# A change to a kernel

A Trainium2 kernel in raw Bass. Each change is traced through the code before it is run; then its result is given, and at the end why.

## The inputs

From the reference program:

~~~python
D_MODEL = 1024
BATCH = 1
SEQ = 128
DEPTH = 2
DEC_BATCH = 1
DEC_SEQ = 512
PAST_LEN = 128
GRID_W = 64
HEAD_DIM = 64
ROPE_BASE = 10000.0
Q_BLOCK = 128
NORM_EPS = 1e-6
NEG_INF = -1e30
DA_HEADS = 4
DA_QK = 32
DA_V = 2 * DA_QK
NA_HEADS = 4
NA_WIN_R = 8
NA_WIN_C = 16
NA_QCOLS = 16
NA_KCOLS = 2 * NA_WIN_C
SW_HEADS = 4
SW_KV_HEADS = 2
SW_WINDOW = 128
SW_BLOCK = SW_WINDOW
MLA_HEADS = 4
MLA_Q_RANK = 256
MLA_KV_RANK = 128
MLA_NOPE = 64
MLA_ROPE = 32
MLA_V = 64
N_BRANCH = 4
BRANCH_WIDTH = D_MODEL // 4
N_EXPERTS = 16
EC_CAPACITY = 2
D_EXPERT = 1024
IN_SIZES = (
    DA_HEADS * 2 * DA_QK, DA_HEADS * 2 * DA_QK, DA_HEADS * DA_V,
    NA_HEADS * HEAD_DIM, NA_HEADS * HEAD_DIM, NA_HEADS * HEAD_DIM,
    SW_HEADS * HEAD_DIM, SW_KV_HEADS * HEAD_DIM, SW_KV_HEADS * HEAD_DIM,
    MLA_Q_RANK, MLA_KV_RANK, MLA_ROPE,
)
IN_DIM = sum(IN_SIZES)
kernel_name = "hybrid_diffusion_prefix_step"
~~~

The reference program's inputs, by name, type and shape:

~~~text
x_prompt: float32 [1, 128, 1024]
x_sample: float32 [1, 512, 1024]
cache_diff_k: float32 [1, 2, 128, 4, 64]
cache_diff_v: float32 [1, 2, 128, 4, 64]
cache_na_k: float32 [1, 2, 128, 4, 64]
cache_na_v: float32 [1, 2, 128, 4, 64]
cache_swa_k: float32 [1, 2, 128, 2, 64]
cache_swa_v: float32 [1, 2, 128, 2, 64]
cache_mla_ckv: float32 [1, 2, 128, 128]
cache_mla_kpe: float32 [1, 2, 128, 32]
c: float32 [1, 1024]
c_ctx: float32 [1024]
w_mod: float32 [2, 1024, 6144]
b_mod: float32 [2, 6144]
g_norm1: float32 [2, 1024]
g_norm2: float32 [2, 1024]
w_in: float32 [2, 1024, 2464]
da_lambda: float32 [2, 4, 32]
da_subln: float32 [2, 64]
na_rpb: float32 [2, 4, 15, 31]
sw_sink: float32 [2, 4]
mla_q_norm: float32 [2, 256]
mla_w_uq: float32 [2, 256, 384]
mla_kv_norm: float32 [2, 128]
mla_w_ukv: float32 [2, 128, 512]
w_gate: float32 [2, 1024, 4096]
w_branch: float32 [2, 4, 256, 1024]
w_out: float32 [2, 1024, 1024]
w_router: float32 [2, 1024, 16]
w_e_gate: float32 [2, 16, 1024, 1024]
w_e_up: float32 [2, 16, 1024, 1024]
w_e_down: float32 [2, 16, 1024, 1024]
g_final: float32 [1024]
~~~

## The kernel

This version passes the check below. Parts that the changes do not touch are left out, as marked.

~~~python
import math
from contextlib import ExitStack
import numpy as np
import concourse.bass as bass
from concourse import mybir
F32 = mybir.dt.float32
F32R = mybir.dt.float32r
U32 = mybir.dt.uint32
ALU = mybir.AluOpType
ACT = mybir.ActivationFunctionType
AX = mybir.AxisListType
D, L, P = 1024, 2, 128
NS, NP = 512, 128
T = (NS + NP) // P
TS = NS // P
KD = D // P
GRID_W, HEADS, HD, DQK = 64, 4, 64, 32
NOPE, ROPE_D = 64, 32
DM_ = NOPE + ROPE_D
# ... lines 20 to 26 left out
NW = 512
KC = 2
NQ = KD // KC
RING = 8
HIGH = 4
RING_E = 16
HIGH_E = 8
SLOT_E = [8, 9, 10, 11, 12, 0, 1, 2, 3, 4, 5, 6, 7, 13, 14, 15]
FIRST = [(0, 0), (0, 1), (0, 2), (0, 3), (0, 4), (0, 5), (1, 1), (1, 4)]
N_FIRST = len(FIRST)
GAINS = [q for q, (_, s) in enumerate(FIRST) if s in (1, 4)]
# ... lines 38 to 43 stand in the diff
N_GATE = 8
CH_DENSE = 6 * NQ + (NQ + 1) * N_GATE + 2 * NQ
CH_EXP = 6 * NQ
CH_GATE0 = 2 * NQ
LOOPED = NE // 2 - 1
CH_LAYER = CH_DENSE + NE * CH_EXP
N_CHUNKS = CH_MOD + L * CH_LAYER
W_IN = {"D": (2048, 416), "Aq": (0, 256), "Akv": (256, 512), "Bq": (768, 256), "Bkv": (1024, 512), "C": (1536, 512)}
GATES = [("D", 0), ("D", 1), ("A", 0), ("A", 1), ("B", 0), ("B", 1), ("C", 0), ("C", 1)]
# ... lines 53 to 60 left out
def plan_units():
    units, passes = [], 0
    for bi, (br, b) in enumerate(BLOCKS):
# ... lines 64 to 66 left out
        for hh, m in order:
# ... lines 68 to 70 left out
            elif br == "C":
# ... lines 72 to 77 left out
            elif br == "A":
# ... lines 79 to 90 left out
SCALE = {"A": DQK ** -0.5, "B": HD ** -0.5, "C": HD ** -0.5, "D": DM_ ** -0.5}
# ... lines 92 to 97 left out
def segments(u):
# ... lines 99 to 102 left out
    for k0, n in runs:
        a, w = k0 * P, n * P
        while w:
            s = min(w, NW - col % NW)
# ... lines 107 to 111 left out
def plan_steps():
    at = [[[], [], []] for _ in range(N_UNIT + 2)]
    def spread(items, s0, s1):
        weight = [W_IN[pc[1]][1] if pc[0] == "W" else NW for _, pc, _, _ in items]
# ... lines 116 to 140 left out
def plan_uses():
    order = [x for name in ("D", "Aq", "Akv") for x in parts(("W", name))] + [("prep", 0, g) for g in range(4)]
    order += [x for step in AT for slot in step for x in slot] + TAIL
    use, freed, full, at, before, last, open_at = {}, {}, {}, {}, {}, [None, None], None
# ... lines 145 to 169 left out
    for i, x in enumerate(seq):
        if x[2] == T - 1:
            c = CHUNK0[x[1]] + x[3] + HIGH
# ... lines 173 to 182 left out
def width_of(g):
# ... lines 184 to 188 left out
    return NW
def plan_ring():
    slot, fills, free, hslot, hfree = [], [], [], [], []
    count, last, hlast = [0] * RING_E, [None] * RING_E, [None] * HIGH_E
    for g in range(N_CHUNKS):
        e = (g - CH_MOD) % CH_LAYER - CH_DENSE if g >= CH_MOD else -1
        a, h = (SLOT_E[e % RING_E], e % HIGH_E) if e >= 0 else (g % RING, g % HIGH)
# ... lines 196 to 218 left out
def hybrid_step(nc, x_prompt, x_sample, cache_diff_k, cache_diff_v, cache_na_k, cache_na_v, cache_swa_k,
# ... lines 220 to 226 left out
    with ctx:
# ... lines 228 to 234 left out
        rpb_dram = nc.dram_tensor("rpb_padded", (L, HEADS * 15, 127), F32, kind="Internal").ap()
# ... lines 236 to 238 left out
        sb("ring_mem", [P, RING * KC * NW])
        att_at = nc.sbuf_base
        att = sb("att", [P, 9952])
        ring = nc.alloc_sbuf_tensor_at("ring", [P, RING_E, KC, NW], F32, offset=(ring_at + 31) // 32 * 32)
        low = over("low", [P, RING_E, KC, NW], ring_at, 0)
        high_at = nc.sbuf_base
        sb("high_mem", [P, HIGH * KC * NW])
        high = over("high", [P, HIGH_E, KC, NW], high_at, 0)
        hT = [sb("hT_high", [P, KD, T * P], F32R), sb("hT_low", [P, KD, T * P], F32R)]
        U_at = nc.sbuf_base
        U = sb("U", [P, 7680])
# ... lines 250 to 257 left out
        xn = att[:, 5120:7168].rearrange("p (b n) -> p b n", b=2)
        sq = att[:, 7168:8192]
# ... lines 260 to 282 left out
        mergedT = hT
# ... lines 284 to 290 left out
        sig = rows(sigr, 0, NW)
# ... lines 292 to 315 left out
        modrow = U[0:5, 2048:4096].rearrange("p (b n) -> p b n", b=2)
        modsum = U[0:2, 4096:6144].rearrange("p (b n) -> p b n", b=2)
        g_row = U[0:2, 6144:7168]
        pair_sum = sb("pair_sum", [5, 2])
# ... lines 320 to 325 left out
        ss, eps, sd, rstd = st[:, 0:5], st[:, 5:6], st[:, 10:15], st[:, 15:20]
# ... lines 327 to 339 left out
        def bank(i, a=0, b=NW):
            return ps[i // 2][:, NW * (i % 2) + a:NW * (i % 2) + b]
# ... lines 342 to 344 left out
        high_done, low_dve = sem("high_done"), sem("low_dve")
# ... lines 346 to 354 left out
        eps_set, sq_done = sem("eps_set"), sem("sq_done")
        gain_in = [sem(f"gain_in{i}") for i in range(2)]
        sum_ready = sem("sum_ready")
        x_in = [sem(f"x_in{i}") for i in range(T)]
        sd_ready, xn_ready = sem("sd_ready"), sem("xn_ready")
        norm_tr, norm_high, norm_low = sem("norm_tr"), sem("norm_high"), sem("norm_low")
# ... lines 361 to 381 left out
        wo_full, wo_half, x_new = sem("wo_full"), sem("wo_half"), sem("x_new")
# ... lines 383 to 393 left out
        y_ready, y_out, added = sem("y_ready"), sem("y_out"), sem("added")
        pe_held, pool_held = sem("pe_held"), sem("pool_held")
        dve_step, pool_step = sem("dve_step"), sem("pool_step")
        N_CONST = 6
        N_SMALL = 17
        N_ADD = 6 * T
        BUF = 2
        def tok_in(l, m):
# ... lines 402 to 407 stand in the diff
            return 16 * ((3 if m % 2 == 0 else 2) * l + m // 2 + 1)
        def w_chunk(w, n0, width, kq):
            return w.rearrange("(k p) n -> p k n", p=P)[:, kq * KC:(kq + 1) * KC, n0:n0 + width]
        def three(out, lhs, rhs_high, rhs_low, start, stop):
            nc.tensor.matmul(out, lhs[0], rhs_high, start=start, stop=False)
            nc.tensor.matmul(out, lhs[0], rhs_low, start=False, stop=False)
            return nc.tensor.matmul(out, lhs[1], rhs_high, start=False, stop=stop)
        def bank_use(r, a=0, b=NW):
# ... lines 416 to 438 left out
        def _(sp):
# ... lines 440 to 446 left out
            def fill(g, src, width=NW):
                if SLOT_FREE[g] is not None:
                    sp.wait_ge(ring_used, SLOT_FREE[g])
                sp.dma_start(ring[:, SLOT[g], :, 0:width], src).then_inc(ring_full[SLOT[g]], 16)
# ... lines 451 to 466 left out
            for l in range(L):
# ... lines 468 to 485 left out
                for dst, src in small:
                    sp.dma_start(dst, src).then_inc(small_in, 16)
                for dst, src in [
# ... lines 489 to 497 left out
                ]:
                    sp.dma_start(dst, src).then_inc(small_in, 16)
                n = 0
                def dense(w, n0, width=NW, chunks=NQ):
# ... lines 502 to 506 left out
                for kind, i in STREAM:
# ... lines 508 to 513 left out
                    elif kind == "G":
                        dense(w_gate[l], BR_NO[GATES[i][0]] * D + GATES[i][1] * NW)
                    else:
                        dense(w_branch[l, BR_NO[GATES[i][0]]], GATES[i][1] * NW, chunks=1)
                for j in range(2):
                    dense(w_out[l], j * NW)
                g0 = chunk_no(l, CH_DENSE)
                def matrix(w, n, g, i=None):
                    for k in range(KD):
                        src = w[l].rearrange("e (k p) n -> p e k n", p=P)[:, bass.ds(n, 1), k:k + 1, :]
                        if i is not None:
                            sp.wait_ge(ring_used, i * (2 * CH_EXP) + SLOT_FREE[g + k])
                        elif SLOT_FREE[g + k] is not None:
# ... lines 527 to 529 left out
                        if i is None and SLOT[g + k] == 13:
                            sp.wait_ge(x_new, T * (l + 1))
                            sp.wait_ge(xn_ready, T * (2 * l + 2))
                            for j in range(4):
                                later_fill(GAP_FIRST[l] * KD + j)
                            sp.wait_ge(norm_tr, 2 * T * (2 * l + 2))
                            for b in range(2):
                                sp.wait_ge(xn_out[b], xn_store(l, 4 - b))
                        sp.dma_start(ring[:, SLOT[g + k], :, :].rearrange("p h n -> p (h n)"),
                                     src.rearrange("p e k n -> p (e k n)")).then_inc(ring_full[SLOT[g + k]], 16)
# ... lines 540 to 558 left out
        @block.tensor
        def _(pe):
            mm, tr = nc.tensor.matmul, nc.tensor.transpose
            def split_done(g, i=None):
                pe.wait_ge(low_dve, g + 1 if i is None else i * (2 * CH_EXP) + (g + 1))
            def turn4(dst, src, done):
                for k in range(4):
                    ins = tr(dst(k), src(k), ident[:, :])
                ins.then_inc(done, 1)
# ... lines 568 to 579 stand in the diff
                            mm(bank(b)[0:2, :], csT[:, k, 0:2], low[:, g % RING, h, :], start=False, stop=False, skip_group_check=True)
                        ins = mm(bank(b)[0:4, :], csT[:, k, :], high[:, g % HIGH, h, :], start=(k == 0), stop=(k == KD - 1))
# ... lines 582 to 601 stand in the diff
                    n, k = n0 + j // KD, j % KD
                    c = n * KD + k
                    if k == 0:
                        pe.wait_ge(later_b[n % 2], 16 * (n // 2 + 1))
                        for h in range(2):
                            mm(bank(LATER_BANKS[n][h])[0:2, :], ones[b_at[n]:b_at[n] + 1, :], box[n][b_at[n]:b_at[n] + 1, h * NW:(h + 1) * NW],
                               start=True, stop=False)
                    pe.wait_ge(later_full[LATER_SLOT[c]], 16 * LATER_FILLS[c])
                    for h in range(2):
                        ins = mm(bank(LATER_BANKS[n][h])[0:2, :], csf[:, k, :], later_slot[LATER_SLOT[c]][:, h * NW:(h + 1) * NW],
                                 start=False, stop=(k == KD - 1))
# ... lines 613 to 627 stand in the diff
                    pe.wait_ge(xe_ready, 2 * NE * l)
                def bank_free(r):
                    if BEFORE[r] is not None:
                        by, n = FREED[BEFORE[r]]
                        if by == "act":
                            pe.wait_ge(tile_act, N_USE["act"] * l + n)
                        else:
                            pe.wait_ge(tile_dve, N_USE["dve"] * l + n)
                def dense(pc, m, kq):
# ... lines 637 to 644 left out
                    left = oT if kind == "B" else hT
# ... lines 646 to 652 left out
                    elif kk == n - 1:
                        ins.then_inc(tile_full, 1)
                def dense_tile(pc, m):
                    for kq in range(NQ):
                        dense(pc, m, kq)
                def ct(m):
                    if m < T:
                        pe.wait_ge(cn_ready, T * l + m + 1)
                        pe.wait_ge(kpe_ready, TS * l + min(m + 1, TS))
                    else:
# ... lines 663 to 668 stand in the diff
                        for k in range(2):
                            tr(bank(b, k * P, (k + 1) * P), uD[:, m, k * P:(k + 1) * P], ident[:, :])
                    tr(bank(b, 3 * P, 4 * P)[0:DM_, :], uD[:, m, 320:416] if m < T else c_kpe, ident[:, :]).then_inc(ct_tr, 1)
                def qm(m):
                    pe.wait_ge(ct_ev, 6 * l + m + 1)
                    if m >= 2:
                        pe.wait_ge(qm_ready, T * l + m - 1)
# ... lines 676 to 687 stand in the diff
                    dense_tile(("W", "Aq"), m)
                for m in range(T):
                    ct(m)
                    if m == T - 1:
                        ct(T)
                    if m:
                        qm(m - 1)
                    dense_tile(("W", "Akv"), m)
                qm(T - 1)
                pe.wait_ge(ct_ev, 6 * l + 6)
                for kb in range(6):
                    ins = mm(bank(kb // 2, 256 * (kb % 2), 256 * (kb % 2) + 256), ckvT[:, kb * P:(kb + 1) * P],
# ... lines 700 to 702 left out
                def prep(bi, g):
# ... lines 704 to 721 left out
                    elif br == "D":
                        a, e = (0, 512) if g == 2 else (512, 768)
                        ins = mm(bank_use(r, 0, e - a)[0:NOPE, :], w_ukv[:, 128 * b:128 * b + NOPE], ckvT[:, a:e], start=True, stop=True)
# ... lines 725 to 728 left out
                def scores(ui):
# ... lines 730 to 741 left out
                    for i, (col, a, w) in enumerate(runs):
                        for (r0, rn), p in maps:
                            ins = mm(ps[p % 2][:, col:col + w], qT[r0:r0 + rn, b, un["m"] * P:(un["m"] + 1) * P],
# ... lines 745 to 747 left out
                def turn(ui):
# ... lines 749 to 758 left out
                    for i in range(len(un["kb"])):
                        dst = bank(4, i * P, (i + 1) * P) if i < 4 else bank(6, 0, P)
                        ins = tr(dst, prob[:, un["passes"][0] % 4, i * P:(i + 1) * P], ident[:, :])
                    ins.then_inc(t_full, 1)
                def values(ui):
# ... lines 764 to 768 left out
                    for i, kb in enumerate(un["kb"]):
                        ins = mm(bank(6, P, P + HD), probT[:, ui % 2, i * P:(i + 1) * P], v_src(un, kb),
# ... lines 771 to 783 left out
                def between(work):
                    for what, *x in work:
                        if what == "dense":
                            dense(*x)
                        elif what == "prep":
                            prep(*x)
                        elif what == "oT":
# ... lines 791 to 804 left out
                for m in range(T):
# ... lines 806 to 808 left out
                    for half in range(2):
                        turn4(lambda k: bank(2 * (m % 2) + half, k * P, (k + 1) * P),
                              lambda k: merged[:, m, (4 * half + k) * P:(4 * half + k + 1) * P], mt_tr)
                def w_out_tile(half, m):
# ... lines 813 to 815 left out
                    if r >= 4 + T:
                        pe.wait_ge(x_new, T * l + r - 3 - T)
                    elif r >= 4:
# ... lines 819 to 824 left out
                            kk = kq * KC + k
                            ins = three(bank(4 + r % 4), [t[:, kk, m * P:(m + 1) * P] for t in mergedT],
                                        high[:, HSLOT[g], k, :], low[:, SLOT[g], k, :], kk == 0, kk == KD - 1)
                        if m == T - 1:
                            ins.then_inc(ring_used, 1)
                    if m < T - 1:
                        ins.then_inc(wo_full, 1)
                for m in range(T):
                    w_out_tile(0, m)
# ... lines 834 to 840 stand in the diff
                pe.wait_ge(wr_ready, l + 1)
                for m in range(T):
                    pe.wait_ge(norm_low, 2 * (T * q2 + m + 1))
                    for k in range(KD):
                        ins = three(bank(6 + m % 2, 0, P)[0:NE, :], [t[:, k, :] for t in w_r2], hT[0][:, k, m * P:(m + 1) * P],
# ... lines 846 to 852 stand in the diff
                part = GAP_PARTS[l]
                later_chunks(l, 0, part[0], GAP_FIRST[l])
                pe.wait_ge(aff_ready, l + 1)
                for m in range(T):
                    ins = tr(bank(1 + m // 4, (m % 4) * P, (m % 4 + 1) * P)[0:NE, :], lg[:, m, :], ident[:, :])
                ins.then_inc(affT_tr, 1)
                later_chunks(l, part[0], part[1], GAP_FIRST[l])
                pe.wait_ge(top_ready, l + 1)
                tr(bank(3, 0, NE)[0:CAP, :], top_v[:, :], ident[0:NE, 0:NE])
# ... lines 862 to 927 left out
        def _(act):
# ... lines 929 to 939 left out
            def high_part(dst, src, done):
                return A(dst, src.rearrange("p (k n) -> p k n", k=4), ACT.Copy).then_inc(done, 1)
            act.wait_ge(const_in, 16 * N_CONST)
            for g in range(2):
                A(csf[:, :, g], cT[:, g, :], ACT.Silu).then_inc(cs_ready, 1)
            act.wait_ge(cs_ready, 2)
            A(csT[:, :, 0:2], csf[:, :, :], ACT.Copy).then_inc(cs_ready, 1)
            def mod_evac(q):
                act.wait_ge(ring_used, KD * (q + 1))
                if q >= 2:
                    act.wait_ge(mod_sum, q - 1)
# ... lines 951 to 961 stand in the diff
                if n:
                    act.wait_ge(later_out, 16 * n)
# ... lines 964 to 988 stand in the diff
                    wait_full(act, l, r)
                    if kind == "W":
                        w = W_IN[name][1]
                        if name == "C" and m == 0:
                            act.wait_ge(kv_out["A"], 32 * (l + 1))
                        A({"D": uD, "Aq": qA, "Akv": kvA, "Bq": qB, "Bkv": kvB, "C": uC}[name][:, m, :], bank_use(r, 0, w),
                          ACT.Copy).then_inc(tile_act, 1)
                    else:
# ... lines 997 to 999 left out
                        elif j > 2:
                            act.wait_ge(g_add, N_ADD * l + (j - 3) * T + m + 1)
                        A(sig[:, m, :], bank_use(r), ACT.Tanh, scale=0.5).then_inc(tile_act, 1)
                def dense(pc, m, kq):
                    if pc[0] != "B" and kq == NQ - 1:
                        tile_out(pc, m)
                    if m == T - 1:
                        split_high(chunk_no(l, CHUNK0[pc] + kq + HIGH))
                def dense_tile(pc, m):
                    for kq in range(NQ):
                        dense(pc, m, kq)
                def ct_out(m):
                    act.wait_ge(ct_tr, 6 * l + m + 1)
                    b = m % 4
                    at = (m + 1) * P if m < T else 0
                    if m < T:
                        A(cqT[:, :, m * P:(m + 1) * P], bank(b, 0, 2 * P).rearrange("p (k n) -> p k n", k=2), ACT.Copy)
                    A(ckvT[:, at:at + P], bank(b, 2 * P, 3 * P), ACT.Copy)
# ... lines 1018 to 1030 stand in the diff
                        for b in range(2):
                            act.wait_ge(mod_out[b], 16 * (N_FIRST // 2))
                    if m:
                        dense_tile(("W", "D"), m - 1)
                dense_tile(("W", "D"), T - 1)
                for m in range(T):
                    dense_tile(("W", "Aq"), m)
                    if m == 1:
                        act.wait_ge(c_var, l + 1)
                        A(r10, v10, ACT.Sqrt).then_inc(c_sd, 1)
# ... lines 1041 to 1050 left out
                def prep_out(bi, g):
# ... lines 1052 to 1059 left out
                    elif br == "C":
# ... lines 1061 to 1071 left out
                def between(work):
                    for what, *x in work:
                        if what == "dense":
                            dense(*x)
                        elif what == "prep":
                            prep_out(*x)
                        elif what == "oT":
                            turn_o_high(*x)
                        elif x[0] == 2:
                            act.wait_ge(on_var, l + 1)
                            A(r20, v20, ACT.Sqrt).then_inc(on_sd, 1)
                for g in range(4):
                    prep_out(0, g)
                for ui in range(N_UNIT + 2):
                    if ui < N_UNIT:
                        un = UNITS[ui]
                        w = len(un["kb"]) * P
                        for p in un["passes"]:
# ... lines 1090 to 1092 left out
                            A(prob[:, p % 4, 0:w], ps[p % 2][:, 0:w], ACT.Exp, bias=negm[:, p % 8:p % 8 + 1],
                              scale=SCALE[un["br"]], accum_out=sm[:, p % 8:p % 8 + 1]).then_inc(p_ready, 1)
                        if un["br"] == "C":
                            p, h = un["passes"][0], un["head"]
                            A(es[:, ui % 4:ui % 4 + 1], sink_b[:, h:h + 1], ACT.Exp, bias=negm[:, p % 8:p % 8 + 1],
                              scale=SCALE["C"]).then_inc(es_ready, 1)
# ... lines 1099 to 1109 left out
                for m in range(T):
                    for half in range(2):
                        act.wait_ge(mt_tr, 2 * (T * l + m) + half + 1)
                        A(mergedT[0][:, 4 * half:4 * half + 4, m * P:(m + 1) * P],
                          bank(2 * (m % 2) + half).rearrange("p (k n) -> p k n", k=4), ACT.Identity, scale=0.5).then_inc(mt_high, 1)
                act.wait_ge(wr_in, 16 * (l + 1))
                A(w_r2[0][:, :, :], w_r, ACT.Copy).then_inc(wr_high, 1)
                for c in range(CH_OUT, CH_OUT + NQ):
                    split_high(chunk_no(l, c) + HIGH)
# ... lines 1119 to 1121 left out
                for m in range(2):
                    rms(q2, m)
                for m in range(T):
                    if m + 2 < T:
                        rms(q2, m + 2)
                    norm_highs(q2, m)
# ... lines 1128 to 1131 left out
                for c in range(CH_OUT + NQ, CH_DENSE):
                    split_high(chunk_no(l, c) + HIGH)
# ... lines 1134 to 1136 left out
                def rows_high(b, turned):
                    for half in range(2):
                        act.wait_ge(xe_tr, turned + (half + 1))
                        high_part(xeT[0][:, b, 4 * half:4 * half + 4, :], bank(6 + half, 0, 4 * CAP), xe_high)
# ... lines 1141 to 1144 left out
                def hid_high(dst, n_exp):
                    for half in range(2):
                        act.wait_ge(hid_tr, n_exp * 2 + (half + 1))
                        high_part(dst[:, 4 * half:4 * half + 4, :], bank(6 + half, 0, 4 * CAP), hidT_high)
# ... lines 1149 to 1160 left out
                def last_two(i):
                    n_exp = i * 2 + NE * l
                    for j in range(10 * NQ):
# ... lines 1164 to 1175 left out
                        elif l + 1 < L and j < 8 * NQ + HIGH:
                            split_high(chunk_no(l + 1, j - 8 * NQ))
                act.wait_ge(lg_full, l + 1)
                for j in range(HIGH, HIGH_E):
# ... lines 1180 to 1191 left out
            for m in range(T):
                rms(2 * L, m)
        @block.vector
        def _(dve):
# ... lines 1196 to 1201 left out
            def split_low(g):
                dve.wait_ge(high_done, g + 1)
                w = width_of(g)
                V.tensor_tensor(low[:, SLOT[g], :, 0:w], ring[:, SLOT[g], :, 0:w], high[:, HSLOT[g], :, 0:w].bitcast(F32),
                                ALU.subtract).then_inc(low_dve, 1)
            def low_part(dst, src, top, done):
                V.tensor_tensor(dst, src.rearrange("p (k n) -> p k n", k=4), top.bitcast(F32), ALU.subtract).then_inc(done, 1)
# ... lines 1209 to 1223 left out
            V.memset(eps, EPS).then_inc(eps_set, 1)
# ... lines 1225 to 1227 left out
            V.tensor_tensor(pair_sum[:, :], ident[0:5, 0:2], ident[0:5, 2:4], ALU.add).then_inc(pair_ready, 1)
            dve.wait_ge(pair_ready, 1)
            V.tensor_scalar(pair_sum[:, :], pair_sum[:, :], ident[0:5, 4:5], None, ALU.add).then_inc(pair_ready, 1)
            dve.wait_ge(cs_ready, 3)
            V.tensor_tensor(csT[:, :, 2:4], csf[:, :, :], csT[:, :, 0:2].bitcast(F32), ALU.subtract).then_inc(cs_ready, 1)
            def mod_copy(q):
                dve.wait_ge(mod_sum, q + 1)
                if q >= 2:
                    dve.wait_ge(mod_out[q % 2], 16 * (q // 2))
# ... lines 1237 to 1257 stand in the diff
                dve.wait_ge(sd_ready, t + 1)
                then(V.reciprocal(rstd[:, m:m + 1], sd[:, m:m + 1]))
                if m >= 2 and not last:
                    dve.wait_ge(norm_tr, 2 * (t - 1))
                    if q % 2:
                        dve.wait_ge(xn_out[m % 2], xn_store(q // 2, m) - 16)
                if last:
                    if m >= 2:
                        dve.wait_ge(y_done[m % 2], 16 * (m // 2))
                    V.scalar_tensor_tensor(out=xn[:, m % 2, :], in0=xt[:, m, :], scalar=rstd[:, m:m + 1], in1=gfin_b,
                                           op0=ALU.mult, op1=ALU.mult).then_inc(xn_ready, 1)
                else:
                    g = 1 if m < TS else 0
                    if m in (0, TS):
                        dve.wait_ge(gain_in[1 - g], 32 * (q + 1))
# ... lines 1273 to 1292 stand in the diff
                lows(("W", "Aq"))
                dve.wait_ge(small_in, 16 * N_SMALL * (l + 1))
                for m in range(T):
                    dve.wait_ge(tile_act, N_USE["act"] * l + count_of("dense", ("W", "D"), m))
                    then(V.tensor_tensor_reduce(sqs[:, :], uD[:, m, 0:QR], uD[:, m, 0:QR], 1.0, 0.0, ALU.mult, ALU.add, s10[:, 2 * m:2 * m + 1]))
                    then(V.tensor_tensor_reduce(sqs[:, 0:KVR], uD[:, m, QR:384], uD[:, m, QR:384], 1.0, 0.0, ALU.mult, ALU.add, s10[:, 2 * m + 1:2 * m + 2]))
                then(V.tensor_scalar(v10[:, 0:10:2], s10[:, 0:10:2], 1.0 / QR, EPS, ALU.mult, ALU.add))
                V.tensor_scalar(v10[:, 1:10:2], s10[:, 1:10:2], 1.0 / KVR, EPS, ALU.mult, ALU.add).then_inc(c_var, 1)
                for m in range(TS):
# ... lines 1302 to 1320 left out
                for m in range(T):
# ... lines 1322 to 1324 left out
                    src = bank(4 + 2 * (m % 2), 0, HEADS * DM_)
                    dst = uD[:, m, 0:HEADS * DM_]
                    if m == T - 1:
                        V.tensor_copy(dst, src).then_inc(qm_ready, 1)
                        continue
                    then(V.tensor_copy(dst, src))
                    X = dst.rearrange("p (h n) -> p h n", h=HEADS)[:, :, NOPE:DM_].rearrange("p h (a j q) -> p h a j q", a=2, j=2)
# ... lines 1332 to 1346 left out
                def gate_mul(j, m):
# ... lines 1348 to 1350 left out
                    dst = merged[:, m, j % 2 * NW:(j % 2 + 1) * NW] if j < 2 else sig[:, m, :]
                    V.scalar_tensor_tensor(out=dst, in0=sig[:, m, :], scalar=1.0, in1=bank_use(r),
# ... lines 1353 to 1377 left out
                def between(work):
                    for what, *x in work:
                        if what == "dense":
# ... lines 1381 to 1383 left out
                            for c in LOWS_AFTER.get(("dense", pc, m, kq), []):
                                split_low(chunk_no(l, c))
                        elif what == "oT":
                            turn_o_low(*x)
                        elif what == "on":
# ... lines 1389 to 1442 left out
                for c in LOWS_END:
                    split_low(chunk_no(l, c))
                for m in range(T):
                    for half in range(2):
                        ks = slice(4 * half, 4 * half + 4)
                        dve.wait_ge(mt_high, 2 * (T * l + m) + half + 1)
                        V.scalar_tensor_tensor(out=mergedT[1][:, ks, m * P:(m + 1) * P],
                                               in0=bank(2 * (m % 2) + half).rearrange("p (k n) -> p k n", k=4), scalar=0.5,
                                               in1=mergedT[0][:, ks, m * P:(m + 1) * P].bitcast(F32),
# ... lines 1452 to 1454 left out
                def residual(half, m, g):
                    cols = slice(half * NW, (half + 1) * NW)
# ... lines 1457 to 1460 left out
                    dve.wait_ge(x_in[m], 16 * (q2 + 1))
                    then(V.tensor_tensor(wo_tmp, bank(4 + (T * half + m) % 4), gate1_b[:, 1 if m < TS else 0, cols], ALU.mult))
                    ins = V.tensor_tensor(xt2[:, m, cols], xt2[:, m, cols], wo_tmp, ALU.add)
                    if half:
                        ins.then_inc(x_new, 1)
                        dve.wait_ge(x_new, T * l + m + 1)
                    else:
                        ins.then_inc(wo_half, 1)
                        dve.wait_ge(wo_half, T * l + m + 1)
                dve.wait_ge(gate1_in, 32 * (l + 1))
                for m in range(T):
                    residual(0, m, chunk_no(l, CH_OUT + NQ - 1))
                for c in range(CH_OUT, CH_OUT + NQ):
                    split_low(chunk_no(l, c) + HIGH)
                for m in range(T + 2):
                    if m < T:
# ... lines 1477 to 1483 stand in the diff
                z = bank(4, 0, T * NE).rearrange("p (m e) -> p m e", m=T)
                col = lambda i: lgs[:, i, :].rearrange("p (m o) -> p m o", o=1).broadcast_to([P, T, NE])
                then(V.tensor_reduce(lgs[:, 0, :], z, AX.X, ALU.max))
                V.tensor_tensor(lg[:, :, :], z, col(0), ALU.subtract).then_inc(lg_sub, 1)
                dve.wait_ge(lg_exp, l + 1)
                then(V.tensor_reduce(lgs[:, 1, :], lg[:, :, :], AX.X, ALU.add))
                then(V.reciprocal(lgs[:, 1, :], lgs[:, 1, :]))
                V.tensor_tensor(lg[:, :, :], lg[:, :, :], col(1), ALU.mult).then_inc(aff_ready, 1)
                dve.wait_ge(affT_tr, l + 1)
                then(V.tensor_copy(affT[:, 0:NS], bank(1)[0:NE, :]))
                then(V.tensor_copy(affT[:, NS:NS + NP], bank(2, 0, NP)[0:NE, :]))
                for a, n, r0, rounds in ((0, NS, 0, CAP_S // 8), (NS, NP, CAP_S, CAP_P // 8)):
                    for r in range(rounds):
                        v8 = slice(r0 + 8 * r, r0 + 8 * r + 8)
                        src = affT[:, a:a + n]
                        then(V.max(top_v[:, v8], src))
                        then(V.max_index(top_i[:, v8], top_v[:, v8], src))
                        if r < rounds - 1:
                            then(V.match_replace(src, top_v[:, v8], src, -1.0))
# ... lines 1503 to 1510 left out
                def rows_low(b, highs):
                    for half in range(2):
                        ks = slice(4 * half, 4 * half + 4)
                        dve.wait_ge(xe_high, highs + (half + 1))
                        low_part(xeT[1][:, b, ks, :], bank(6 + half, 0, 4 * CAP), xeT[0][:, b, ks, :], xe_ready)
                def y_half(half, e, used, first=4):
                    dve.wait_ge(ring_used, used)
                    return V.scalar_tensor_tensor(out=ybuf[0:CAP, e, half * NW:(half + 1) * NW], in0=bank(first + half)[0:CAP, :],
                                                  scalar=gate_c[:, e:e + 1], in1=gate2_b[0:CAP, half * NW:(half + 1) * NW],
                                                  op0=ALU.mult, op1=ALU.mult)
                g0 = chunk_no(l, CH_DENSE)
                def hid_product(n_exp, used):
                    dve.wait_ge(ring_used, used)
                    for half in range(2):
                        dve.wait_ge(silu_ready, n_exp * 2 + (half + 1))
                        V.tensor_tensor(hid[0:CAP, half * NW:(half + 1) * NW], sil[0:CAP, half, :], bank(2 + half)[0:CAP, :], ALU.mult).then_inc(hid_ready, 1)
# ... lines 1527 to 1530 left out
                def hid_low(dst, top, n_exp):
                    for half in range(2):
                        ks = slice(4 * half, 4 * half + 4)
                        dve.wait_ge(hidT_high, n_exp * 2 + (half + 1))
                        low_part(dst[:, ks, :], bank(6 + half, 0, 4 * CAP), top[:, ks, :], hidT_low)
# ... lines 1536 to 1557 left out
                def last_two(i):
                    n_exp = i * 2 + NE * l
                    for j in range(10 * NQ):
# ... lines 1561 to 1581 left out
                        elif l + 1 < L and j < 8 * NQ + HIGH:
                            split_low(chunk_no(l + 1, j - 8 * NQ))
# ... lines 1584 to 1586 left out
                for j in range(HIGH, HIGH_E):
                    split_low(g0 + j)
                rows_low(0, 2 * NE * l)
                for j in range(CH_GATE0):
                    split_low(g0 + j + HIGH_E)
# ... lines 1592 to 1597 left out
            for m in range(T):
                dve.wait_ge(x_in[m], 16 * (2 * L + 1))
                stats(2 * L, m, last=True)
        @block.gpsimd
        def _(pool):
# ... lines 1603 to 1619 left out
            def bias_in(q):
# ... lines 1621 to 1623 left out
                pool.dma_start(modrow[4:5, q % 2, :], b_mod[l:l + 1, s * D:(s + 1) * D]).then_inc(bm_full[q % 2], 16)
# ... lines 1625 to 1627 left out
            def mod_store(q):
                l, s = FIRST[q]
                pool.wait_ge(sum_ready, q + 1)
                pool.dma_start(mod_dram[l][:, s * D:(s + 1) * D], modsum[:, q % 2, :]).then_inc(mod_out[q % 2], 16)
# ... lines 1632 to 1637 left out
            def mod_in(q, g):
                l, w = divmod(q, 2)
                for dst, i in ((gain_b[w], 3 * w + 1), (shift_b[w], 3 * w)):
                    pool.dma_start(dst[:, g, :], mod_dram[l, g:g + 1, i * D:(i + 1) * D].broadcast_to([P, D])).then_inc(gain_in[1 - g], 16)
            for l in range(L):
                q1, q2 = 2 * l, 2 * l + 1
# ... lines 1644 to 1646 left out
                for m in range(T):
                    pool.dma_start(xt1[:, m, :], tok_in(l, m)).then_inc(x_in[m], 16)
                    if l and m < 2:
                        mod_in(q1, 1 - m)
                if l:
                    later_store(TURN_NO)
                    pool.wait_ge(later_out, 16 * (TURN_NO + 1))
                if l == 0:
                    for q in range(N_FIRST):
                        if q + 1 < N_FIRST:
                            bias_in(q + 1)
# ... lines 1658 to 1664 stand in the diff
                                mod_in(q1, g)
                    for b in range(2):
                        pool.wait_ge(mod_out[b], 16 * (N_FIRST // 2))
                def rope_rows(X, t0, tmp, heads, d4):
                    w = 4 * d4
                    X = X.rearrange("p (h a j q) -> p h a j q", h=heads, a=2, j=2)
                    return rope_tile(X, rope_at[:, t0:t0 + w], rope_at[:, t0 + w:t0 + 2 * w], tmp, heads, d4)
                def kv_store(br, pairs):
                    for dst, src in pairs:
                        pool.dma_start(dst, src).then_inc(kv_out[br], 16)
# ... lines 1675 to 1690 left out
                pool.wait_ge(norm_tr, 2 * T * (q1 + 1))
                def na_load(b, h):
                    for r in range(2):
                        off = ((l * HEADS + 2 * b + h) * 15 + 1 - r) * 127
                        src = bass.AP(rpb_dram.tensor, off, [[1, GRID_W], [127, 14], [1, GRID_W]])
                        pool.dma_start(na_tab[64 * r:64 * r + 64, h, :].rearrange("p (j n) -> p j n", n=GRID_W), src).then_inc(natab_in[h], 16)
# ... lines 1697 to 1720 left out
                for j in range(2, N_GATE):
                    if j == 6:
# ... lines 1723 to 1725 left out
                        for m in range(T):
                            pool.dma_start(xt2[:, m, :], tok_in(l, m)).then_inc(x_in[m], 16)
                        for g in range(2):
                            pool.dma_start(gate1_b[:, g, :], mod_dram[l, g:g + 1, 2 * D:3 * D].broadcast_to([P, D])).then_inc(gate1_in, 16)
                    for m in range(T):
# ... lines 1731 to 1733 left out
                        dst = merged[:, m, j % 2 * NW:(j % 2 + 1) * NW]
                        G.tensor_tensor(dst, dst, sig[:, m, :], ALU.add).then_inc(g_add, 1)
# ... lines 1736 to 1739 left out
                for g in (1, 0):
                    mod_in(q2, g)
                for m in range(T):
                    pool.wait_ge(x_new, T * l + m + 1)
                    pool.dma_start(x_dram[m * P:(m + 1) * P, :], xt2[:, m, :]).then_inc(x_out, 16)
                    pool.wait_ge(xn_ready, T * q2 + m + 1)
                    pool.dma_start(xn_dram[m * P:(m + 1) * P, :], xn[:, m % 2, :]).then_inc(xn_out[m % 2], 16)
# ... lines 1747 to 1780 left out
            for m in range(T):
                pool.dma_start(xt1[:, m, :], tok_in(L, m)).then_inc(x_in[m], 16)
            for m in range(T):
                pool.wait_ge(xn_ready, T * q + m + 1)
                dst = y_sample[0, m * P:(m + 1) * P, :] if m < TS else y_prompt[0]
                pool.dma_start(dst, xn[:, m % 2, :]).then_inc(y_done[m % 2], 16)
# ... lines 1787 to 1814 left out
    return np.eye(P, dtype=np.float32), rope, np.ascontiguousarray(np.concatenate([na, na], axis=0)[:, ::-1]), sw
# ... lines 1816 to 1830 left out
~~~

## The check

Each version is built for the chip and then run in the instruction-level simulator with its race detector on. The run must end, and the outputs must be finite and agree with the reference within bounds. A version can fail by a data race, a semaphore race, a deadlock, NaN or inf, wrong values, a read of memory that it has not written, or a refusal by the build. The simulator fills memory that was never written with NaN and refuses most reads of bytes that still belong to an earlier tile. The race detector takes semaphore waits and drains, with what follows from them, as order. Queue order serves between TensorE's matmuls and transposes, except in the row-tile case below; on another engine it does not order a compute instruction's write after an earlier compute instruction's read, whatever the distance. It also counts as data races, when nothing orders them, two engines on one PSUM bank and 32-partition quadrant, reads included; two matmuls from different row tiles of one tiling mode into one bank and quadrant; and two Pool instructions in which different Q7 cores both read or both write the same 16 partitions, the cores being counted from each operand's start partition. A wait on an engine's compute instruction covers its earlier compute instructions. Most reads of SBUF or PSUM bytes last written under another tensor's name are refused, padding included.

## Change 1, to the kernel above

~~~diff
--- before.py
+++ after.py
@@ -38,6 +38,7 @@
 CH_MOD = KD * N_FIRST
 LATER = [(1, 0), (1, 3), (1, 2), (1, 5)]
 LATER_BANKS = [(0, 5), (4, 7), (2, 3), (0, 5)]
+NORM_FROM = N_FIRST - T
 GAP_PARTS = {0: (3, 12, 16), 1: (2, 6, 8)}
 GAP_FIRST = {0: 0, 1: 3}
 TURN_NO = 2
@@ -402,6 +403,8 @@
             if l == 0:
                 return x_sample[0, m * P:(m + 1) * P, :] if m < TS else x_prompt[0]
             return x_dram[m * P:(m + 1) * P, :]
+        def norm_bank(q, m, half):
+            return (2 * (m % 2) + half) if q else 4 + 2 * (m % 2) + half
         def xt_of(q):
             return xt2 if q % 2 else xt1
         def xn_store(l, m):
@@ -568,12 +571,22 @@
             pe.wait_ge(const_in, 16 * N_CONST)
             pe.wait_ge(cs_ready, 4)
             pe.wait_ge(pair_ready, 2)
+            def norm_turn(q, m):
+                t = T * q + m
+                pe.wait_ge(xn_ready, t + 1)
+                if m >= 2:
+                    pe.wait_ge(norm_low, 2 * (t - 1))
+                for half in range(2):
+                    b = norm_bank(q, m, half)
+                    turn4(lambda k: bank(b, k * P, (k + 1) * P),
+                          lambda k: xn[:, m % 2, (4 * half + k) * P:(4 * half + k + 1) * P], norm_tr)
             def mod_rows(q):
                 for k in range(KD):
                     g = KD * q + k
                     pe.wait_ge(low_dve, g + 1)
                     if k == 0 and q >= 2:
                         pe.wait_ge(mod_row, q - 1)
+                        pe.wait_ge(sum_ready, q - 1)
                     for h in range(2):
                         b = 2 * (q % 2) + h
                         if k:
@@ -582,20 +595,19 @@
                         if k == 0:
                             ins = mm(bank(b)[0:2, :], csT[:, k, 0:2], low[:, g % RING, h, :], start=False, stop=False, skip_group_check=True)
                     ins.then_inc(ring_used, 1)
+                    if k == 1 and q:
+                        mod_tail(q - 1)
+                    if k == KD - 1 and q >= NORM_FROM:
+                        norm_turn(0, q - NORM_FROM)
             def mod_tail(q):
                 pe.wait_ge(mod_row, q + 1)
                 pe.wait_ge(bm_full[q % 2], 16 * (q // 2 + 1))
-                if q >= 2:
-                    pe.wait_ge(sum_ready, q - 1)
                 for h in range(2):
-                    ins = mm(bank(4 + 2 * (q % 2) + h)[0:2, :], pair_sum[:, :], modrow[:, q % 2, h * NW:(h + 1) * NW], start=True, stop=True)
+                    ins = mm(bank(2 * (q % 2) + h)[0:2, :], pair_sum[:, :], modrow[:, q % 2, h * NW:(h + 1) * NW], start=True, stop=True)
                 ins.then_inc(mod_sum, 1)
             for q in range(N_FIRST):
                 mod_rows(q)
-                if q:
-                    mod_tail(q - 1)
             mod_tail(N_FIRST - 1)
-            pe.wait_ge(sum_ready, N_FIRST)
             pe.wait_ge(ones_set, 1)
             def later_chunks(l, a, b, n0):
                 for j in range(a, b):
@@ -613,15 +625,6 @@
                     ins.then_inc(later_used, 1)
             for l in range(L):
                 q1, q2 = 2 * l, 2 * l + 1
-                def norm_turn(q, m, banks):
-                    t = T * q + m
-                    pe.wait_ge(xn_ready, t + 1)
-                    if m >= 2:
-                        pe.wait_ge(norm_low, 2 * (t - 1))
-                    for half in range(2):
-                        b = banks + 2 * (m % 2) + half
-                        turn4(lambda k: bank(b, k * P, (k + 1) * P),
-                              lambda k: xn[:, m % 2, (4 * half + k) * P:(4 * half + k + 1) * P], norm_tr)
                 if l:
                     later_chunks(l, 0, KD, TURN_NO)
                     pe.wait_ge(y_ready, NE * l + 1)
@@ -663,6 +666,8 @@
                         pe.wait_ge(small_in, 16 * N_SMALL * (l + 1))
                     if m >= 4:
                         pe.wait_ge(ct_ev, 6 * l + m - 3)
+                    elif l == 0:
+                        pe.wait_ge(sum_ready, N_FIRST)
                     b = m % 4
                     tr(bank(b, 2 * P, 3 * P), uD[:, m, 256:384] if m < T else c_ckv, ident[:, :])
                     if m < T:
@@ -676,12 +681,15 @@
                     for k in range(2):
                         ins = mm(bank(4 + 2 * (m % 2), 0, HEADS * DM_), cqT[:, k, m * P:(m + 1) * P], w_uq[:, k, :], start=(k == 0), stop=(k == 1))
                     ins.then_inc(qm_full, 1)
-                norm_turn(q1, 0, 0)
+                if l:
+                    norm_turn(q1, 0)
+                else:
+                    pe.wait_ge(norm_low, 2 * T)
                 for m in range(T):
                     if l and m == 0:
                         pe.wait_ge(later_ev, TURN_NO + 1)
-                    if m < T - 1:
-                        norm_turn(q1, m + 1, 0)
+                    if l and m < T - 1:
+                        norm_turn(q1, m + 1)
                     pe.wait_ge(norm_low, 2 * (T * q1 + m + 1))
                     dense_tile(("W", "D"), m)
                 for m in range(T):
@@ -834,7 +842,7 @@
                 for m in range(T):
                     w_out_tile(1, m)
                     if m >= 2:
-                        norm_turn(q2, m - 2, 0)
+                        norm_turn(q2, m - 2)
                 def turn_logits(m):
                     pe.wait_ge(lgT_ev, T * l + m + 1)
                     return tr(bank(4, NE * m, NE * (m + 1)), affT[:, m * P:(m + 1) * P], ident[0:NE, 0:NE])
@@ -846,7 +854,7 @@
                                     hT[1][:, k, m * P:(m + 1) * P], k == 0, k == KD - 1)
                     ins.then_inc(lgT_full, 1)
                     if m + 3 < T:
-                        norm_turn(q2, m + 3, 0)
+                        norm_turn(q2, m + 3)
                     if m:
                         turn_logits(m - 1)
                 turn_logits(T - 1).then_inc(lg_full, 1)
@@ -951,11 +959,32 @@
                 for h in range(2):
                     ins = A(modrow[0:4, q % 2, h * NW:(h + 1) * NW], bank(2 * (q % 2) + h)[0:4, :], ACT.Copy)
                 ins.then_inc(mod_row, 1)
+            def rms(q, m):
+                t = T * q + m
+                if q % 2:
+                    act.wait_ge(x_new, T * (q // 2) + m + 1)
+                else:
+                    act.wait_ge(x_in[m], 16 * (q + 1))
+                if t:
+                    act.wait_ge(sd_ready, t)
+                A(sq, xt_of(q)[:, m, :], ACT.Square, accum_out=ss[:, m:m + 1]).then_inc(sq_done, 1)
+                act.wait_ge(sq_done, t + 1)
+                A(sd[:, m:m + 1], ss[:, m:m + 1], ACT.Sqrt, bias=eps, scale=1.0 / D).then_inc(sd_ready, 1)
+            def norm_highs(q, m):
+                t = T * q + m
+                for half in range(2):
+                    act.wait_ge(norm_tr, 2 * t + half + 1)
+                    high_part(hT[0][:, 4 * half:4 * half + 4, m * P:(m + 1) * P], bank(norm_bank(q, m, half)), norm_high)
+            act.wait_ge(eps_set, 1)
             for g in range(HIGH):
                 split_high(g)
             for q in range(N_FIRST):
                 for k in range(KD):
                     split_high(KD * q + k + HIGH)
+                    if k == 0 and q >= NORM_FROM:
+                        rms(0, q - NORM_FROM)
+                if q >= NORM_FROM:
+                    norm_highs(0, q - NORM_FROM)
                 mod_evac(q)
             def later_out_rows(n):
                 act.wait_ge(later_used, KD * (n + 1))
@@ -964,25 +993,8 @@
                 for h in range(2):
                     ins = A(box[n][0:2, h * NW:(h + 1) * NW], bank(LATER_BANKS[n][h])[0:2, :], ACT.Copy)
                 ins.then_inc(later_ev, 1)
-            act.wait_ge(eps_set, 1)
             for l in range(L):
                 q1, q2 = 2 * l, 2 * l + 1
-                def rms(q, m):
-                    t = T * q + m
-                    if q % 2:
-                        act.wait_ge(x_new, T * l + m + 1)
-                    else:
-                        act.wait_ge(x_in[m], 16 * (q + 1))
-                    if t:
-                        act.wait_ge(sd_ready, t)
-                    A(sq, xt_of(q)[:, m, :], ACT.Square, accum_out=ss[:, m:m + 1]).then_inc(sq_done, 1)
-                    act.wait_ge(sq_done, t + 1)
-                    A(sd[:, m:m + 1], ss[:, m:m + 1], ACT.Sqrt, bias=eps, scale=1.0 / D).then_inc(sd_ready, 1)
-                def norm_highs(q, m):
-                    t = T * q + m
-                    for half in range(2):
-                        act.wait_ge(norm_tr, 2 * t + half + 1)
-                        high_part(hT[0][:, 4 * half:4 * half + 4, m * P:(m + 1) * P], bank(2 * (m % 2) + half), norm_high)
                 def tile_out(pc, m):
                     kind, name = pc
                     r = USE["dense", pc, m]
@@ -1018,13 +1030,14 @@
                     for z in range(2):
                         ins = A(kT[NOPE:DM_, z, at:at + P], bank(b, 3 * P, 4 * P)[NOPE:DM_, :], ACT.Copy)
                     ins.then_inc(ct_ev, 1)
-                rms(q1, 0)
                 if l:
+                    rms(q1, 0)
                     later_out_rows(TURN_NO)
                 for m in range(T):
-                    if m + 1 < T:
+                    if l and m + 1 < T:
                         rms(q1, m + 1)
-                    norm_highs(q1, m)
+                    if l:
+                        norm_highs(q1, m)
                     if l and m == 0:
                         act.wait_ge(later_out, 16 * (TURN_NO + 1))
                     if l == 0 and m == 0:
@@ -1237,21 +1250,12 @@
                 if q in GAINS:
                     dve.wait_ge(g_row_in, 16 * (GAINS.index(q) + 1))
                 for h in range(2):
-                    dst, src = modsum[:, q % 2, h * NW:(h + 1) * NW], bank(4 + 2 * (q % 2) + h)[0:2, :]
+                    dst, src = modsum[:, q % 2, h * NW:(h + 1) * NW], bank(2 * (q % 2) + h)[0:2, :]
                     if q in GAINS:
                         ins = V.scalar_tensor_tensor(out=dst, in0=src, scalar=1.0, in1=g_row[:, h * NW:(h + 1) * NW], op0=ALU.add, op1=ALU.mult)
                     else:
                         ins = V.tensor_copy(dst, src)
                 ins.then_inc(sum_ready, 1)
-            for g in range(HIGH):
-                split_low(g)
-            for q in range(N_FIRST):
-                for k in range(KD):
-                    split_low(KD * q + k + HIGH)
-                    if k == 1 and q >= 2:
-                        mod_copy(q - 2)
-            mod_copy(N_FIRST - 2)
-            mod_copy(N_FIRST - 1)
             def stats(q, m, last=False):
                 t = T * q + m
                 xt = xt_of(q)
@@ -1273,20 +1277,34 @@
                     then(V.scalar_tensor_tensor(out=xn[:, m % 2, :], in0=xt[:, m, :], scalar=rstd[:, m:m + 1], in1=gain_b[q % 2][:, g, :],
                                                 op0=ALU.mult, op1=ALU.mult))
                     V.tensor_tensor(xn[:, m % 2, :], xn[:, m % 2, :], shift_b[q % 2][:, g, :], ALU.add).then_inc(xn_ready, 1)
-            def norm_lows(q, m, banks):
+            def norm_lows(q, m):
                 t = T * q + m
                 for half in range(2):
                     ks = slice(4 * half, 4 * half + 4)
                     dve.wait_ge(norm_high, 2 * t + half + 1)
-                    low_part(hT[1][:, ks, m * P:(m + 1) * P], bank(banks + 2 * (m % 2) + half), hT[0][:, ks, m * P:(m + 1) * P], norm_low)
+                    low_part(hT[1][:, ks, m * P:(m + 1) * P], bank(norm_bank(q, m, half)), hT[0][:, ks, m * P:(m + 1) * P], norm_low)
+            for g in range(HIGH):
+                split_low(g)
+            for q in range(N_FIRST):
+                for k in range(KD):
+                    if k == 0 and q > NORM_FROM:
+                        norm_lows(0, q - NORM_FROM - 1)
+                    split_low(KD * q + k + HIGH)
+                    if k == 2 and q:
+                        mod_copy(q - 1)
+                    if k == 4 and q >= NORM_FROM:
+                        dve.wait_ge(x_in[q - NORM_FROM], 16)
+                        stats(0, q - NORM_FROM)
+            norm_lows(0, T - 1)
+            mod_copy(N_FIRST - 1)
             for l in range(L):
                 q1, q2 = 2 * l, 2 * l + 1
-                for m in range(T + 1):
+                for m in range(T + 1 if l else 0):
                     if m < T:
                         dve.wait_ge(x_in[m], 16 * (q1 + 1))
                         stats(q1, m)
                     if m >= 1:
-                        norm_lows(q1, m - 1, 0)
+                        norm_lows(q1, m - 1)
                 def lows(pc):
                     for kq in range(NQ):
                         split_low(chunk_no(l, CHUNK0[pc] + kq))
@@ -1477,7 +1495,7 @@
                         residual(1, m, chunk_no(l, CH_DENSE - 1))
                         stats(q2, m)
                     if m >= 2:
-                        norm_lows(q2, m - 2, 0)
+                        norm_lows(q2, m - 2)
                 for c in range(CH_OUT + NQ, CH_DENSE):
                     split_low(chunk_no(l, c) + HIGH)
                 dve.wait_ge(lg_full, l + 1)
@@ -1658,7 +1676,7 @@
                         mod_store(q)
                         if q in GAINS[:-1]:
                             gain_row_in(GAINS[GAINS.index(q) + 1])
-                        if q == 2:
+                        if q == 1:
                             for b in range(2):
                                 pool.wait_ge(mod_out[b], 16)
                             for g in (1, 0):
~~~

### Trace

1. Hunks in order.
 - `NORM_FROM = N_FIRST - T` = 8 - 5 = 3.
 - `norm_bank(q, m, half)`: banks 4-7 for q = 0, banks 0-3 otherwise.
 - PE: `norm_turn` is hoisted; `mod_rows` gains a `sum_ready` wait, calls `mod_tail(q - 1)` after k = 1 and `norm_turn(0, q - 3)` after k = 7.
 - PE: `mod_tail` moves from banks 4-7 to 0-3 and loses its wait; `sum_ready >= N_FIRST` leaves the top level.
 - PE: `ct` gains that wait for l = 0, m < 4. Layer 0 skips its own norm turns and waits `norm_low >= 2 * T`.
 - PE: the later `norm_turn` calls drop the bank argument.
 - ACT: `rms`, `norm_highs` hoisted into the modulation loop; `eps_set` wait earlier; layer 0 skips them.
 - DVE: `mod_copy` reads banks 0-3, one trip earlier; `norm_lows`, `stats` enter the loop.
 - Pool: `mod_in` moves from q = 2 to q = 1.

2. Can the tail's matmul overwrite modulation rows not yet evacuated? `mod_tail(q)` writes `bank(2 * (q % 2) + h)[0:2, :]`, which `mod_evac(q)` reads at [0:4]. The tail waits `mod_row >= q + 1`, incremented on that evacuation's last copy. For q = 2 this is banks 0, 1 and value 3. The tail runs after k = 1 of trip 3, whose rows are in banks 2, 3, so its start flag clears bits only where no group is open.

3. Can a following row group reach the bank while DVE still reads the tail? `mod_rows(q)` at k = 0 waits `mod_row, q - 1` and `sum_ready, q - 1`. For q = 2: banks 0, 1, `sum_ready >= 1`, so `mod_copy(0)` has finished. For q = 7: banks 2, 3, `sum_ready >= 6`, so `mod_copy(5)` has finished. The new wait replaces the one removed from `mod_tail`. The K = 5 tail and the K = 128 rows never meet unordered in a bank, because an ACT or DVE read with its semaphore lies between.

4. Buffers around the tail. `modrow` is rewritten by `mod_evac(q)` after `mod_sum >= q - 1`, meaning tail q - 2 is done. `modsum` is rewritten after `mod_out[q % 2] >= 16 * (q // 2)`. Moving `mod_copy` from q - 2 to q - 1 leaves both counts right. `bias_in`'s own wait is left out, and its semaphores still count in the same order.

5. Is there a cycle in a middle trip, q = 5 (chunks 40-47)?
 - PE: chunk 40, chunk 41, `mod_tail(4)` waiting `mod_row >= 5`.
 - ACT before `mod_evac(4)`: `split_high(43)`, with its high slot last held by chunk 39, then `norm_highs(0, 1)` needing `norm_tr` up to 4. PE issued `norm_turn(0, 1)` after chunk 39, at the end of trip 4.
 - That turn waits `xn_ready >= 2`, from `stats(0, 1)` at DVE trip 4, k = 4. It in turn needs `sd_ready >= 2` from `rms(0, 1)` at ACT trip 4, k = 0.
 - DVE at trip 5: `norm_lows(0, 1)`, splits 44, 45, 46, then `mod_copy(4)` waiting `mod_sum >= 5`. PE's tail 4 needs only chunks 40 and 41, already split by DVE during trip 4.
 Every awaited item was issued earlier on its own queue, so the middle trip advances.

6. First norm trip, q = 3. `stats(0, 0)` waits `gain_in[0] >= 32`. Pool issues `mod_in` after `mod_store(1)`, following `mod_copy(1)` at DVE trip 2, k = 2. Are the necessary rows stored? `mod_in(0, g)` reads slices 1 and 0, which are `FIRST[1]` and `FIRST[0]`; the waits on both `mod_out[b] >= 16` cover exactly these stores, no third being issued yet. The Trainium skill's DMA page warns that two DMAs in flight on one semaphore make an intermediate count ambiguous; each of these waits sees one store. `x_in[m]` loads precede the Pool modulation loop, so they cannot depend on it.

7. Last trip, q = 7. PE: chunk 63, `norm_turn(0, 4)`, then `mod_tail(7)` on banks 2, 3 waiting `mod_row >= 8`. ACT: `split_high(67)`, `norm_highs(0, 4)`, `mod_evac(7)`. DVE: `stats(0, 4)` at k = 4 with `gain_in[1] >= 32`, splits to 67, `norm_lows(0, 4)`, `mod_copy(7)`. The order is consistent and total splits still end at 67.

8. Norm banks 4-7 within the loop. m = 0 uses 4, 5; m = 1 uses 6, 7; m = 2 returns to 4, 5 after `norm_low >= 2`, both halves of m = 0. DVE's low waits on ACT's `norm_high`, so ACT's read is covered too. `xn` slot m % 2 is rewritten only after `norm_tr >= 2 * (m - 1)`. ACT's `sq` rewrite follows `sd_ready >= t`. PSUM collisions, which the Trainium skill's PSUM page places per bank and quadrant, have no unordered pair here: ACT on half 1 and DVE on half 0 are different banks.

9. Handover to layer 0. Do dense tiles in banks 4-7 meet unread norm data? PE waits `norm_low >= 10` before the first D tile, all five tiles. Can a tile meet `mod_copy(7)` in banks 2, 3? `bank_use` is left out. Before the change, D tiles ran beside norm turns in banks 0-3 with no bank wait between them, so D tiles in 0-3 would already have collided there. The D chunks are 64-67, split before `mod_copy(7)`; Aq chunks are split after it in DVE order, so `low_dve` covers Aq. `ct(0)` to `ct(3)` wait `sum_ready >= 8`.

10. Does an earlier `norm_tr` or `xn_ready` let another engine overwrite live modulation data? Pool's `norm_tr` wait comes after its own `mod_out[b] >= 64`. ACT keeps `mod_out` before its first `uD` tile. SP's small-load waits and destinations are left out; `modrow`, `modsum` and `g_row` are in `U`, while `xn` and `sq` are in `att` at 5120-8192. Modulation chunks use ring slots 0-7, all below `att`, and high slots 0-3, below `hT`. The positions of `csT` and `gain_b` are unprinted; nothing printed puts them under the new early writes.

11. Other norms. `rms` uses `T * (q // 2)`, equal to T * l for q2. q = 1, 2, 3 map to banks 0-3 as before. `eps_set` precedes the first `rms`; `ident` is covered by `const_in`. New operands are the same kinds on the same engines.

12. Weighing: no printed line yields an unordered pair, a cycle or a stale read. The riskiest new access is `mod_tail` sharing banks 0-3 with `mod_rows`; `pe.wait_ge(sum_ready, q - 1)` at k = 0 closes it, and `norm_low, 2 * T` closes the handover of banks 4-7. What remains is overlays in left-out lines. The forecast is a pass.

Verdict before the run: it passes the check (chance of passing: 80 in 100).

### Result

The version passed the check. It also gave the right result on a Trainium2 chip.

## Why change 1 passed

A near version failed with a data race:

~~~text
PsumBankConflict: PSUM bank conflict (core 0): PE WRITE(bank2) and the earlier DVE READ(bank2) both use PSUM bank 5, partitions 0-31, and nothing orders them: the earlier instruction is DVE instruction #113 and engine PE is only synchronized with DVE instructions through #108.
Prior Instruction I-16429 : DVE TensorTensor wait:S[norm_high]>=10 out=[dt.float32r@hT_low_set+3072:[[5120, 128], [640, 4], [1, 128]]] in=[dt.float32@bank2_set+512:[[1024, 128], [1, 512]], dt.float32@hT_high_set+3072:[[5120, 128], [640, 4], [1, 128]]] op=AluOpType.subtract  update:S[norm_low]++1
[cut]
~~~

From that version to this one:

~~~diff
--- before.py
+++ after.py
@@ -684,4 +684,6 @@
                 if l:
                     norm_turn(q1, 0)
+                else:
+                    pe.wait_ge(norm_low, 2 * T)
                 for m in range(T):
                     if l and m == 0:
~~~

The easiest place to break is the handover of banks 4-7. For q = 0, layer 0's first norm, `norm_bank` puts the norm transposes there, and DVE reads them again in `norm_lows`. The first D tiles follow on PE, whose own wait at m = 0 is only `norm_low` >= 2. The line that holds is `pe.wait_ge(norm_low, 2 * T)`: 2 * 5 = 10, both halves of all five blocks.

The near version lacks it. The message's DVE read waits `norm_high` >= 10, which is t = 4, half = 1, in bank 4 + 2 * (4 % 2) + 1 = 5: the last `norm_lows(0, T - 1)` read. PE was synchronized only through #108. Counting back from #113, two lows and splits 67, 66 and 65 leave #108 as the last instruction of `stats(0, 4)`, the `xn_ready` that `norm_turn(0, 4)` awaits. The PE write is therefore likely a matmul of the first D tile on chunk 64; the message does not print it, and `bank_use` is left out.

The rule, two engines on one bank and quadrant, is in the check and the message; the Trainium skill's PSUM page reports it as a chip error. Before the change the norm used banks 0-3, apart from those tiles by the same inference.

The trace in hindsight. The forecast was right. Step 9 decided it: it names the handover to the D tiles and the wait that covers all five blocks, and step 12 repeats `norm_low, 2 * T`, though it ranks the tail's sharing of banks 0-3 as riskier. Steps 9 and 10 rested on left-out lines: the banks of `bank_use`, the D chunk numbers, and the places of `csT` and `gain_b`. The result settles the doubt about overlays for this version; the near run confirms that PE writes bank 5 after the norm, which step 9 could only infer.

To carry over. When a change moves PSUM work to other banks, list the next writer of those banks and check that its wait covers the last reader, here all 2 * T lows and not just the block it consumes.
